# A change to a kernel

A Trainium2 kernel in raw Bass. Each change is traced through the code before it is run; then its result is given, and at the end why.

## The inputs

From the reference program:

~~~python
D_MODEL = 1024
BATCH = 1
SEQ = 512
DEPTH = 2
N_MIXERS = 2
RWKV_HEAD_SIZE = 64
RWKV_HEADS = D_MODEL // RWKV_HEAD_SIZE
DECAY_LORA = 64
AAA_LORA = 64
GATE_LORA = 160
GN_EPS = 64e-5
N_SHIFT_BRANCHES = 6
POOL_WINDOWS = (2, 4, 8, 16)
POOL_GROUPS = 4
POOL_GROUP_WIDTH = D_MODEL // POOL_GROUPS
PEER_HEADS = 8
N_KEYS = 128
N_EXPERTS = N_KEYS * N_KEYS
PEER_TOPK = 16
PEER_DK = 256
PEER_DK_HALF = PEER_DK // 2
PEER_BLOCK = 128
ALPHA = (2 * DEPTH) ** 0.25
BETA = (8 * DEPTH) ** -0.25
LN_EPS = 1e-5
N_MOD = 6
kernel_name = 'hybrid_rwkv7_pool_peer_deepnorm_adaln'
_drawn_inputs = setup_inputs
def setup_inputs(seed: int = 0) -> dict:
    key = jax.random.key(seed)
    ks = list(jax.random.split(key, 32))
    D = D_MODEL
    n_rwkv = (DEPTH + 1) // 2
    n_pool = DEPTH // 2
    H, N = RWKV_HEADS, RWKV_HEAD_SIZE
    return {
        'x': _normal(ks[0], (BATCH, SEQ, D), 1.0),
        'c': _normal(ks[1], (BATCH, D), 1.0),
        'ada_w': _normal(ks[2], (DEPTH, D, N_MOD * D), D ** -0.5),
        'ada_b': _normal(ks[3], (DEPTH, N_MOD * D), 0.02),
        'ln_g': 1.0 + _normal(ks[4], (DEPTH, 2, D), 0.05),
        'ln_b': _normal(ks[5], (DEPTH, 2, D), 0.02),
        'rw_mu': jax.random.uniform(ks[6], (n_rwkv, N_SHIFT_BRANCHES, D), jnp.float32),
        'rw_w_rkv': _normal(ks[7], (n_rwkv, 3, D, D), D ** -0.5),
        'rw_w0': jax.random.uniform(ks[8], (n_rwkv, D), jnp.float32, -6.0, -1.0),
        'rw_w1': _normal(ks[9], (n_rwkv, D, DECAY_LORA), 0.5 * D ** -0.5),
        'rw_w2': _normal(ks[10], (n_rwkv, DECAY_LORA, D), 0.5 * DECAY_LORA ** -0.5),
        'rw_a0': _normal(ks[11], (n_rwkv, D), 0.1),
        'rw_a1': _normal(ks[12], (n_rwkv, D, AAA_LORA), D ** -0.5),
        'rw_a2': _normal(ks[13], (n_rwkv, AAA_LORA, D), AAA_LORA ** -0.5),
        'rw_g1': _normal(ks[14], (n_rwkv, D, GATE_LORA), D ** -0.5),
        'rw_g2': _normal(ks[15], (n_rwkv, GATE_LORA, D), GATE_LORA ** -0.5),
        'rw_k_k': 0.85 + _normal(ks[16], (n_rwkv, D), 0.05),
        'rw_k_a': 1.0 + _normal(ks[17], (n_rwkv, D), 0.05),
        'rw_r_k': _normal(ks[18], (n_rwkv, H, N), 0.1),
        'rw_lnx_g': 1.0 + _normal(ks[19], (n_rwkv, D), 0.05),
        'rw_lnx_b': _normal(ks[20], (n_rwkv, D), 0.02),
        'rw_w_o': _normal(ks[21], (n_rwkv, D, D), BETA * D ** -0.5),
        'pl_w_in': _normal(ks[22], (n_pool, D, D), D ** -0.5),
        'pl_w_grp': _normal(ks[23], (n_pool, POOL_GROUPS, POOL_GROUP_WIDTH, POOL_GROUP_WIDTH), POOL_GROUP_WIDTH ** -0.5),
        'pl_scale': 1.0 + _normal(ks[24], (n_pool, D), 0.1),
        'pl_w_out': _normal(ks[25], (n_pool, D, D), BETA * D ** -0.5),
        'pe_w_q': _normal(ks[26], (DEPTH, D, PEER_HEADS * PEER_DK), D ** -0.5),
        'pe_keys': _normal(ks[27], (DEPTH, PEER_HEADS, 2, N_KEYS, PEER_DK_HALF), PEER_DK_HALF ** -0.5),
        'pe_u': _normal(ks[28], (DEPTH, N_EXPERTS, D), D ** -0.5),
        'pe_v': _normal(ks[29], (DEPTH, N_EXPERTS, D), BETA),
    }
def setup_inputs(seed=0):
    import zlib
    import numpy as np
    out = dict(_drawn_inputs(seed))
    spreads = {}
    factors = {'rw_w1': 2.95, 'rw_w2': 3.056, 'rw_a0': 3.197, 'rw_lnx_g': 3.126, 'rw_lnx_b': 4.54}
    for name, (base, spread) in spreads.items():
        noise = np.random.default_rng([zlib.crc32(name.encode()), seed]).standard_normal(out[name].shape)
        drawn = base * np.exp(spread * noise) if base else spread * noise
        out[name] = __import__('jax').numpy.asarray(drawn.astype(out[name].dtype))
    for name, factor in factors.items():
        out[name] = (out[name] * factor).astype(out[name].dtype)
    return out
~~~

## The kernel

This version passes the check below. Parts that the changes do not touch are left out, as marked.

~~~python
from contextlib import ExitStack
import concourse.bass as bass
from concourse import mybir
F32 = mybir.dt.float32
F32R = mybir.dt.float32r
U32 = mybir.dt.uint32
ALU = mybir.AluOpType
ACT = mybir.ActivationFunctionType
AX = mybir.AxisListType
P = 128
HEAD = 64
TOPK = 16
POOL_WINDOWS = (2, 4, 8, 16)
DEPTH = 2
# ... lines 15 to 17 left out
N_MOD = 6
# ... lines 19 to 21 left out
    def __init__(self, eng, sem, per=0):
        self.eng, self.sem, self.per, self.base, self.n, self.turn = eng, sem, per, 0, 0, None
# ... lines 24 to 41 left out
def signals(nc, ctx, prefix, made, last):
    def sem(name):
        made.append(nc.alloc_semaphore(prefix + name))
        return made[-1]
# ... lines 46 to 48 left out
    if last:
        ctx.callback(end)
    return sem
class Arena:
    def __init__(self, nc, prefix, offset, end):
        self.nc, self.prefix, self.offset, self.end = nc, prefix, offset, end
    def __call__(self, name, shape, dtype=F32):
# ... lines 56 to 60 left out
        assert self.offset <= self.end, f"{self.prefix}_{name} ends at {self.offset} of {self.end}"
# ... lines 62 to 64 left out
FIRST_MODS = 2
BESIDE_PRODUCTS = DEPTH * N_MOD - FIRST_MODS
# ... lines 67 to 69 left out
HALF_P = P // 2
def scan_views(held):
    at, views = 0, {}
    for name, n in (("masks", 4 * P), ("sums", 2 * P), ("eye", HALF_P), ("pairs", HALF_P), ("levels", SCAN_LEVELS * HALF_P),
                    ("spread", 8 * P)):
        views[name] = held[:, at:at + n]
        at += n
    return views
def turn_x(pe, const, x_sb, banks, x_loaded, x_turned, h_made):
    TT, KT = x_sb.shape[1], x_sb.shape[2] // P
    for k in range(KT):
        if k >= 2:
            pe.wait_ge(h_made, k - 1)
        for t in range(TT):
            if k == 0 and x_loaded is not None:
                pe.wait_ge(x_loaded[t], 16)
            mm = pe.transpose(banks[k % 2][:, t * P:(t + 1) * P], x_sb[:, t, k * P:(k + 1) * P], const["ident"][:])
        mm.then_inc(x_turned, 1)
def modulate(nc, dve, const, layer, which, banks, hT, at, x_turned, h_made):
    KT, S = hT.shape[1], 512
    for k in range(KT):
        dve.wait_ge(x_turned, k + 1)
        col = (layer * N_MOD + which) * KT + k
        shift, scale = const["modT"][:, col:col + 1], const["modT"][:, col + KT:col + KT + 1]
        nc.vector.tensor_scalar(hT[:, k, at:at + S], banks[k % 2][:, 0:S], scale, shift, ALU.mult,
                                ALU.add).then_inc(h_made, 1)
def phase_rwkv_products(nc, made, const, arena, rw, xT, p, cols_in, const_in, heads_in, scan_in, ada, mod_rows):
    with ExitStack() as ctx:
        sem = signals(nc, ctx, "rwp_", made, False)
        KT, S = xT.shape[1], xT.shape[2]
        D = KT * P
        TT = S // P
        HALF = D // 2
        DL, AL, GL = p["w1"].shape[1], p["a1"].shape[1], p["g1"].shape[1]
        GR = GL - P
        NH = D // HEAD
        modT, ones = const["modT"], const["ones"]
        cols = const["cols"]
        cond, biasT, raw = const["cond"], cols[:, AT_BIAS:COLS], const["mod_raw"]
        hT = arena("hT", [P, KT, S + 1])
        xs = arena("xs", [P, 2, KT, S])
        OWN, MORE = KT, TT
        w_own = arena("w", [P, OWN, D])
        w = [w_own[:, n] for n in range(OWN)] + [rw["s"][:, n] for n in range(MORE)]
        tw, ta, tg = arena("tw", [DL + 1, S]), arena("ta", [P, S]), arena("tg", [P, 2, S])
        sq, sig, mu1 = arena("sq", [P, 2, S]), arena("sig", [P, KT]), arena("mu1", [P, 48])
        mod_acc, to_sum, bias1 = arena("mod_acc", [P, D]), arena("to_sum", [P, KT, NH]), arena("bias1", [P, 2 * KT])
        held = rw["held"]
        w1 = held[:, 0:KT * DL].rearrange("p (k e) -> p k e", e=DL)
        a1 = held[:, KT * DL:KT * (DL + AL)].rearrange("p (k e) -> p k e", e=AL)
        g1 = held[:, KT * (DL + AL):KT * (DL + AL + GL)].rearrange("p (k e) -> p k e", e=GL)
        NF = 4
        first_w = [rw[n][:].rearrange("p k s -> p (k s)")[:, 2 * D * b:2 * D * b + 2 * D].rearrange("p (m k q) -> p m k q", m=2, q=P)
                   for n in ("kT", "aT") for b in range(2)]
        first_acc = [sq[:, b, 0:2 * P].rearrange("p (m q) -> p m q", q=P) for b in range(2)]
# ... lines 125 to 133 stand in the diff
        first_sums = [b[:, 0:2 * KT].rearrange("p (m k) -> p m k", k=KT) for b in (mod_bank, norm_bank)]
        cols_loaded, const_loaded, held_loaded = sem("cols_loaded"), sem("const_loaded"), sem("held_loaded")
        x_loaded = [sem(f"x{k}_loaded") for k in range(KT)]
        sig_made, cond_made, mu1_made = sem("sig"), sem("cond"), sem("mu1")
        first_loaded = [sem(f"first{n}_loaded") for n in range(NF)]
        first_step, first_summed = sem("first_step"), sem("first_summed")
# ... lines 140 to 145 stand in the diff
        part_made, xs_made, product_done, evacuated = sem("part_made"), sem("xs_made"), sem("product_done"), sem("evacuated")
        ta_padded = sem("ta_padded")
        sq_made, norm_step, norm_max, norm_root = sem("sq"), sem("norm_step"), sem("norm_max"), sem("norm_root")
        R0, K0, V0 = 0, KT, 2 * KT
        TW = V0 + RING
        V6 = TW + 1
        S0 = V6 + KT - RING
        TG = S0 + 2 * TT
        GA = TG + 2
        TA = GA + TT
        GB = TA + 1
        A0 = GB + TT
        END = A0 + KT
        xs_order = (0, 1, 2, 3, 5, 4)
        slot_of = {0: 0, 1: 1, 2: 0, 3: 1, 5: 1, 4: 0}
        free_after = {2: K0, 3: V0, 5: TW + 1, 4: S0}
        mods_after = {1: 2, 2: 4, 3: 3, 4: 1}
        assert sum(mods_after.values()) == BESIDE_PRODUCTS
# ... lines 164 to 167 left out
        def w_at(n, k):
            at = KT * n + k
            return at % (OWN + MORE), 16 * (at // (OWN + MORE) + 1)
        block = ctx.enter_context(nc.Block())
        @block.sync
        def _(sp):
            def load_first(k):
                if k >= NF:
                    sp.wait_ge(first_step, KT * (k - NF + 1))
                for m in range(2):
                    sp.dma_start(first_w[k % NF][:, m].rearrange("p k q -> p (k q)"), ada[m, k]).then_inc(first_loaded[k % NF], 16)
# ... lines 179 to 184 stand in the diff
            for k in range(KT):
                if k + 1 < KT:
                    load_first(k + 1)
                sp.dma_start(hT[:, k, 1:S + 1], xT[:, k]).then_inc(x_loaded[k], 16)
                load_w(0, k)
# ... lines 190 to 192 left out
            for t, name in ((w1, "w1"), (a1, "a1"), (g1, "g1")):
                sp.dma_start(t, p[name].rearrange("(k p) e -> p k e", p=P)).then_inc(lora_loaded, 16)
            sp.wait_ge(product_done, K0)
            for k in range(MORE, KT):
                load_w(1, k)
            for k in range(KT - MORE):
                load_w(2, k)
            sp.wait_ge(product_done, V0)
            for k in range(KT - MORE, KT):
# ... lines 202 to 209 stand in the diff
            sp.dma_start(mod_rows.rearrange("(m p) -> m p", p=P), raw_rows).then_inc(rows_stored, 16)
            sp.wait_ge(held_loaded, 16)
            sp.wait_ge(rows_stored, 16)
            sp.wait_ge(const_loaded, 32)
        @block.gpsimd
        def _(pool):
            nc.gpsimd.memset(ta[AL:P, :], 0.0).then_inc(ta_padded, 1)
            pool.wait_ge(first_step, KT * 6)
            for n in range(BESIDE_PRODUCTS * KT):
                ahead, slot = NM if n < NV else NG, mod_at(n)[0]
                if n >= ahead:
                    pool.wait_ge(mod_used, n - ahead + 1)
                pool.dma_start(mod_w[slot], ada[FIRST_MODS + n // KT, n % KT]).then_inc(mod_loaded[slot], 16)
        @block.vector
        def _(dve):
            v = nc.vector
            ch = Chain(dve, sem("dve"))
            v.memset(tw[DL:DL + 1, :], 1.0).then_inc(row_made, 1)
# ... lines 228 to 260 left out
            def shift_part(i, n, k):
                dve.wait_ge(h_made, k + 1)
                v.tensor_scalar(xs[:, slot_of[n], k], hT[:, k, 0:S], cols[:, n * KT + k:n * KT + k + 1], None,
                                ALU.mult).then_inc(part_made, 1)
            def own_part(i, n, k):
                dve.wait_ge(part_made, i * KT + k + 1)
                v.scalar_tensor_tensor(out=xs[:, slot_of[n], k], in0=hT[:, k, 1:S + 1], scalar=mu1[:, n * KT + k:n * KT + k + 1],
                                       in1=xs[:, slot_of[n], k], op0=ALU.mult, op1=ALU.add).then_inc(xs_made, 1)
            def add_mod(n):
                k, acc = n % KT, mod_sum[n // KT % 2]
                slot, loaded = mod_at(n)
                dve.wait_ge(mod_loaded[slot], loaded)
                if k == 0:
                    if n >= 2 * KT:
                        dve.wait_ge(mod_summed, n // KT - 1)
                    v.tensor_scalar(acc, mod_w[slot], cond[:, 0:1], None, ALU.mult).then_inc(mod_used, 1)
                else:
                    dve.wait_ge(mod_used, n)
                    v.scalar_tensor_tensor(out=acc, in0=mod_w[slot], scalar=cond[:, k:k + 1], in1=acc, op0=ALU.mult,
                                           op1=ALU.add).then_inc(mod_used, 1)
# ... lines 281 to 289 left out
            for i, n in enumerate(xs_order):
                if n in free_after:
                    dve.wait_ge(product_done, free_after[n])
# ... lines 293 to 298 left out
                if n == 3:
                    n16 = rw["n16"]
                    dve.wait_ge(norm_step, KT)
                    v.tensor_scalar(n16[:], norm_bank[0:NH, :], 1e-24, None, ALU.max).then_inc(norm_max, 1)
                for _ in range(mods_after.get(n, 0) * KT):
                    add_mod(mods)
# ... lines 305 to 311 stand in the diff
            dve.wait_ge(raw_made, 1)
            ch(v.tensor_copy(modT[:, two:], raw[:, two:]))
            for layer in range(DEPTH):
                for n in (1, 4):
                    m = layer * N_MOD + n
                    if m >= FIRST_MODS:
                        of_m = modT[:, m * KT:(m + 1) * KT]
                        ch(v.tensor_scalar(of_m, of_m, 1.0, None, ALU.add))
            dve.wait_ge(raw_turned, 1)
            v.tensor_copy(raw_rows, mod_bank[0:modT.shape[1], 0:P]).then_inc(rows_made, 1)
# ... lines 322 to 334 stand in the diff
                if k >= 2:
                    pe.wait_ge(raw_taken, k - 1)
                for m in range(2):
                    mm = pe.matmul(first_sums[k % 2][:, m, k:k + 1], first_acc[k % 2][:, m], ones[:, 0:1], start=True, stop=True)
                mm.then_inc(first_summed, 1)
            def room(n):
                if n >= RING:
                    pe.wait_ge(evacuated, n - RING + 1)
                return ring[n % RING]
            def product(width, terms):
                n = count[0]
                out = room(n)[0:width, :]
                for j, (lhsT, rhs) in enumerate(terms):
                    mm = pe.matmul(out, lhsT, rhs, start=(j == 0), stop=(j == len(terms) - 1))
                mm.then_inc(product_done, 1)
                count[0] += 1
            def term(n, k, m):
                at, _ = w_at(n, k)
                x = xs[:, slot_of[n], k]
                if n < 2:
                    return w[at][:, m * P:(m + 1) * P], x
                half, t = divmod(m, TT)
                return x[:, t * P:(t + 1) * P], w[at][:, half * HALF:(half + 1) * HALF]
            def step(n, k):
                at, loaded = w_at(n, k)
                pe.wait_ge(w_loaded[at], loaded)
                pe.wait_ge(xs_made, KT * n + k + 1)
                for m in range(RING):
                    out = room(KT * n + m) if k == 0 else ring[(KT * n + m) % RING]
                    mm = pe.matmul(out, *term(n, k, m), start=(k == 0), stop=(k == KT - 1), skip_group_check=True)
                    if k == KT - 1:
                        mm.then_inc(product_done, 1)
                        count[0] += 1
            def rest(n, m):
                product(P, [term(n, k, m) for k in range(KT)])
# ... lines 370 to 382 left out
            for k in range(KT):
                if (1, k) in sums_in:
                    sum_mod(sums_in[1, k])
# ... lines 386 to 392 left out
            sum_mod(2)
# ... lines 394 to 396 left out
            for k in range(KT):
                if (2, k) in sums_in:
                    sum_mod(sums_in[2, k])
# ... lines 400 to 402 left out
                    sum_squares(7)
            pe.wait_ge(lora_loaded, 48)
            pe.wait_ge(xs_made, 4 * KT)
            product(DL, [(w1[:, k], xs[:, slot_of[3], k]) for k in range(KT)])
            sum_mod(7)
# ... lines 408 to 414 stand in the diff
                for t in range(TT):
                    product(P, [(tw[:, t * P:(t + 1) * P], w2[:, half * HALF:(half + 1) * HALF])])
# ... lines 417 to 442 stand in the diff
                product(P, [(a2[:, m * P:(m + 1) * P], ta[:])])
            assert count[0] == END
        @block.scalar
        def _(act):
            def take(n, out, func, width=P, bias=0.0):
                act.wait_ge(product_done, n + 1)
                nc.scalar.activation(out, ring[n % RING][0:width, :], func, bias=bias).then_inc(evacuated, 1)
            def take_v(j):
# ... lines 451 to 456 stand in the diff
            act.wait_ge(cols_loaded, 16)
# ... lines 458 to 464 stand in the diff
                nc.scalar.activation(sq[:, m % 2], ring[(K0 + m) % RING], ACT.Square,
# ... lines 466 to 474 stand in the diff
            nc.scalar.activation(rw["n16"][:], rw["n16"][:], ACT.Sqrt).then_inc(norm_root, 1)
            for half in range(2):
# ... lines 477 to 488 stand in the diff
    return cols.unsqueeze(2).to_broadcast([P, cols.shape[1], n])
def phase_rwkv_scan(nc, made, const, arena, rw, p, D, S, w_o, w_out):
    with ExitStack() as ctx:
        sem = signals(nc, ctx, "scan_", made, True)
        KT, TT = D // P, S // P
        NH = D // HEAD
# ... lines 495 to 502 left out
        cols, ident = const["cols"], const["ident"]
        c_kk, c_ka, c_rk = cols[:, 64:72], cols[:, 72:80], cols[:, 80:88]
        held = scan_views(rw["held"])
        masks, pairs = held["masks"], held["pairs"]
        levels = held["levels"].rearrange("p (n q) -> p n q", q=H)
        n16, to_heads = rw["n16"], held["spread"][0:NH].rearrange("h (m q) -> h m q", q=P)
        half_of = [slice(0, H), slice(H, P)]
        other = [slice(H, P), slice(0, H)]
# ... lines 511 to 553 left out
        def where(K):
            return K % 2, K // 2, slice(RT * (K % 2), RT * (K % 2) + RT)
        def heads(t):
            return t.rearrange("p (h n) -> p h n", n=HEAD)
        def chunk(name, K):
            r, c, mine = where(K)
            return rw[name][:, mine, c * P:(c + 1) * P]
        def finish_y(eng, ch, K):
            r, c, mine = where(K)
            rd = slice(RD * r, RD * r + RD)
            ch(eng.tensor_tensor(heads(tb[:]), heads(rw["v"][:, c, rd]), spread(bonus[:, K % 3], HEAD), ALU.mult))
# ... lines 565 to 568 left out
            eng.tensor_tensor(rw["g"][:, c, rd], rw["g"][:, c, rd], yc[:], ALU.mult).then_inc(y_finished, 1)
# ... lines 570 to 579 left out
        def _(pool):
            g = nc.gpsimd
            ch = Chain(pool, sem("pool"))
            def prepare_keys(K):
# ... lines 584 to 586 left out
                for m in range(RT):
                    n = RT * r + m
                    ins = g.tensor_scalar(t0[:, m], rw["kT"][:, n, c * P:(c + 1) * P], c_kk[:, n:n + 1], None, ALU.mult)
# ... lines 590 to 594 left out
                    ins = g.tensor_scalar(factor[:, m], rw["aT"][:, n, c * P:(c + 1) * P], c_ka[:, n:n + 1], omka[:, n:n + 1],
                                          ALU.mult, ALU.add)
# ... lines 597 to 638 left out
                ch(v.tensor_tensor(t1[:], t0[:], chunk("aT", K), ALU.mult))
# ... lines 640 to 726 left out
        def _(act):
# ... lines 728 to 741 left out
            def take_d(K, n, s):
                act.wait_ge(d_done, STREAMS * (LV + 1) * K + STREAMS * n + (s + 1))
                mine = slice(SH * s, SH * s + SH)
                if n < LV:
                    a.activation(tt[:, :, mine], tB[s], ACT.Copy).then_inc(d_taken, 1)
# ... lines 747 to 749 left out
                a.activation(inv[H:P, mine, 0:H], tB[s][H:P, 1], ACT.Copy).then_inc(last_taken, 1)
            def round_wo(k):
                act.wait_ge(wo_loaded[k], 16)
                a.activation(w_o["hi"][:, k], w_o["raw"][:, k], ACT.Copy).then_inc(wo_rounded, 1)
# ... lines 754 to 756 left out
            def take_u(K):
                act.wait_ge(u_done, K + 1)
                a.activation(us[:], uB, ACT.Copy).then_inc(u_taken, 1)
            def take_nat(K, b):
                act.wait_ge(nat_done, 2 * K + (b + 1))
                a.activation(nat[:, b].rearrange("p m q -> p (m q)"), natB, ACT.Copy).then_inc(nat_taken, 1)
            def round(K, coming, past):
# ... lines 764 to 782 left out
                a.activation(qs[:], qB, ACT.Copy).then_inc(q_taken, 1)
                for s in range(STREAMS):
                    act.wait_ge(z6_done, STREAMS * K + (s + 1))
                    a.activation(zs[0:H, SH * s:SH * s + SH], zb[s][0:H], ACT.Copy).then_inc(z6_taken, 1)
                for s in range(STREAMS):
                    act.wait_ge(x_done, STREAMS * K + (s + 1))
                    a.activation(inv[H:P, SH * s:SH * s + SH, H:P], zb[s][H:P], ACT.Copy).then_inc(x_taken, 1)
# ... lines 790 to 801 left out
        def _(pe):
# ... lines 803 to 817 left out
            def sum_bonus(K):
# ... lines 819 to 822 left out
                for m in range(RT):
                    for h in range(2):
                        part = half_of[h]
                        mm = pe.matmul(bonB[part, 2 * m:2 * m + 2], rkp[:, m, part], rk_sum[:, RT * r + m], start=True, stop=True,
                                       skip_group_check=True)
# ... lines 828 to 836 left out
            def begin(K, s):
                pe.wait_ge(m4_made, RH * K + SH * (s + 1))
                for b in range(2):
                    pe.matmul(XY[s][:, b, 0:SH * H], identR[:], eyeR[:].rearrange("p i q -> p (i q)"), start=True, stop=False,
                              skip_group_check=True)
                pe.wait_ge(pm_made, STREAMS * K + (s + 1))
                for i in range(SH):
# ... lines 844 to 847 left out
                    for h in range(2):
                        part = half_of[h]
                        mm = pe.matmul(tB[s][other[h], 1, i], ident[part, part], pm[part, j], start=False, stop=True,
                                       skip_group_check=True)
                mm.then_inc(d_done, 1)
            def level(K, n):
                before = STREAMS * LV * K + STREAMS * n
                for s in range(STREAMS):
                    pe.wait_ge(d_taken, before + (s + 1))
                    for i in range(SH):
                        j = SH * s + i
                        for h in range(2):
                            part = half_of[h]
                            mm = pe.matmul(zb[s][other[h], i], m4[part, K % 2, j, part], tt[part, 0, j], start=True, stop=True,
                                           skip_group_check=True)
                    mm.then_inc(z_done, 1)
                for s in range(STREAMS):
                    pe.wait_ge(zs_made, before + (s + 1))
                    for i in range(SH):
                        j = SH * s + i
                        for h in range(2):
                            pe.matmul(tB[s][half_of[h], 0, i], tt[other[h], 1, j], zs[other[h], j], start=False, stop=True,
                                      skip_group_check=True)
                        for h in range(2):
                            mm = pe.matmul(tB[s][other[h], 1, i], zs[other[h], j], tt[other[h], 1, j], start=False, stop=True,
                                           skip_group_check=True)
                    mm.then_inc(d_done, 1)
            def join_lower(K):
                for s in range(STREAMS):
                    pe.wait_ge(last_taken, STREAMS * K + (s + 1))
                    for i in range(SH):
                        j = SH * s + i
                        mm = pe.matmul(zb[s][0:H, i], m4[0:H, K % 2, j, H:P], tt[0:H, 0, j], start=True, stop=True,
                                       skip_group_check=True)
# ... lines 882 to 889 left out
            def make_q(K):
# ... lines 891 to 894 left out
                for q in range(RT):
                    m = RT * r + q
                    for h in range(2):
                        pe.matmul(qB[other[h], q * P:(q + 1) * P], AR[:, m, 0, half_of[h]], state[:, m], start=True, stop=False,
                                  skip_group_check=True)
# ... lines 900 to 922 left out
            def make_y(K):
# ... lines 924 to 926 left out
                for q in range(RT):
                    m = RT * r + q
                    for h in range(2):
                        pe.matmul(yB[half_of[h], q * P:(q + 1) * P], AR[:, m, 1, half_of[h]], state[:, m], start=True, stop=False,
                                  skip_group_check=True)
                    for i in range(2):
                        j, lo = 2 * q + i, (2 * m + i) * HEAD
                        mine = slice(j * HEAD, (j + 1) * HEAD)
                        for h in range(2):
                            pe.matmul(yB[half_of[h], mine], m4[:, b, j, P + H * h:P + H * h + H], us[:, mine], start=False, stop=False,
                                      skip_group_check=True)
# ... lines 938 to 1008 left out
def load_norm_rows(sp, kept, layer, which, mod_rows, ln_g, ln_b, loaded):
    D = ln_g.shape[0]
# ... lines 1011 to 1019 left out
    v, D = nc.vector, nt["square"].shape[1]
# ... lines 1021 to 1027 left out
    a, D = nc.scalar, nt["square"].shape[1]
# ... lines 1029 to 1043 left out
def phase_mixer_out(nc, made, const, arena, kept, y_rows, w, x, load_norm):
    with ExitStack() as ctx:
        sem = signals(nc, ctx, "out0_", made, False)
        xt, gate, g_row, b_row = kept["x"], kept["gate"], kept["g_row"], kept["b_row"]
        TT, D = xt.shape[1], xt.shape[2]
        KT, S = D // P, TT * P
        nt = norm_tiles(arena, sem, D, TT)
        yhi, ylo = arena("yhi", [P, KT, S], F32R), arena("ylo", [P, KT, S], F32R)
        ps = ctx.enter_context(nc.psum_tensor("out0_ps", [P, 6, 512], F32))
# ... lines 1053 to 1066 left out
        def _(pe):
# ... lines 1068 to 1073 left out
            def add(t, k):
                ts = slice(t * P, (t + 1) * P)
                for half in range(2):
                    ds = slice(half * 512, (half + 1) * 512)
                    for n, (a, b) in enumerate(((yhi[:, k, ts], w["hi"][:, k, ds]), (yhi[:, k, ts], w["lo"][:, k, ds]),
                                                (ylo[:, k, ts], w["hi"][:, k, ds]))):
                        mm = pe.matmul(yb[t % 2][:, half], a, b, start=(k == 0 and n == 0), stop=(k == KT - 1 and n == 2),
                                       skip_group_check=True)
# ... lines 1082 to 1099 left out
        def _(act):
            for k in range(KT):
                act.wait_ge(turned, k + 1)
                nc.scalar.activation(yhi[:, k], tb[k % 2], ACT.Copy).then_inc(yhi_made, 1)
# ... lines 1104 to 1118 left out
def phase_pool_mixer(nc, made, const, arena, base, kept, w_in, load_norm, p):
    with ExitStack() as ctx:
        sem = signals(nc, ctx, "pool_", made, False)
        xt, gate, g_row, b_row = kept["x"], kept["gate"], kept["g_row"], kept["b_row"]
        TT, D = xt.shape[1], xt.shape[2]
        KT, S = D // P, TT * P
        GROUPS = len(POOL_WINDOWS)
# ... lines 1126 to 1141 left out
        ps = ctx.enter_context(nc.psum_tensor("pool_ps", [P, 8, 512], F32))
        ring, xb, cb = [ps[:, b] for b in range(KT)], [ps[:, 4], ps[:, 5]], ps[:, 6]
# ... lines 1144 to 1149 left out
        product_done, z_made, p_made = sem("product"), sem("z_made"), sem("p_made")
# ... lines 1151 to 1170 left out
        def _(pe):
# ... lines 1172 to 1177 left out
            def add_z(m, k):
                ms = slice(m * P, (m + 1) * P)
                for n, (a, b) in enumerate(((w_in["hi"][:, k, ms], hi[:, k]), (w_in["lo"][:, k, ms], hi[:, k]),
                                            (w_in["hi"][:, k, ms], lo[:, k]))):
                    mm = pe.matmul(ring[m], a, b, start=(k == 0 and n == 0), stop=(k == KT - 1 and n == 2),
                                   skip_group_check=True)
# ... lines 1184 to 1186 left out
            for k in range(KT):
# ... lines 1188 to 1190 left out
                for m in range(FIRST):
                    mm = add_z(m, k)
                    if k == KT - 1:
                        mm.then_inc(product_done, 1)
# ... lines 1195 to 1197 left out
            pe.transpose(cb[:, 0:KT], scale_rows[:], const["ident"][0:KT, 0:KT]).then_inc(scale_turned, 1)
            pe.wait_ge(scale_made, 1)
            for k in range(KT):
                for m in range(FIRST, KT):
                    mm = add_z(m, k)
                    if k == KT - 1:
                        mm.then_inc(product_done, 1)
# ... lines 1205 to 1207 left out
            for m in range(KT):
# ... lines 1209 to 1214 left out
                mm.then_inc(product_done, 1)
            for t in range(TT):
# ... lines 1217 to 1219 left out
                for k in range(KT):
# ... lines 1221 to 1225 left out
                    for half in range(2):
                        ds = slice(half * 512, (half + 1) * 512)
                        for n, (a, b) in enumerate(((hi[:, k, ts], whi[:, k, ds]), (hi[:, k, ts], wlo[:, k, ds]),
                                                    (lo[:, k, ts], whi[:, k, ds]))):
                            mm = pe.matmul(yb[t % 2][:, half], a, b, start=(k == 0 and n == 0), stop=(k == KT - 1 and n == 2),
                                           skip_group_check=True)
                mm.then_inc(y_done, 1)
        @block.scalar
        def _(act):
            a = nc.scalar
            for k in range(KT):
                act.wait_ge(h_made, k + 1)
                a.activation(hi[:, k], hT[:, k], ACT.Copy).then_inc(hi_made, 1)
            def take_z(m):
                act.wait_ge(product_done, m + 1)
                a.activation(zT[:, m, PAD:], ring[m], ACT.Copy).then_inc(z_made, 1)
            for m in range(FIRST):
                take_z(m)
            for k in range(KT - 1):
                act.wait_ge(w_loaded[k], 16)
                act.wait_ge(w_used, k + 1)
                a.activation(whi[:, k], w[:, k], ACT.Copy).then_inc(whi_made, 1)
# ... lines 1248 to 1250 left out
            a.activation(whi[:, KT - 1], w[:, KT - 1], ACT.Copy).then_inc(whi_made, 1)
            act.wait_ge(scale_made, 1)
            for m in range(KT):
                act.wait_ge(product_done, KT + m + 1)
                a.activation(hi[:, m], ring[m], ACT.Copy, scale=scale[:, m:m + 1]).then_inc(yhi_made, 1)
# ... lines 1256 to 1258 left out
        def _(dve):
# ... lines 1260 to 1289 left out
            for g, win in enumerate(POOL_WINDOWS):
# ... lines 1291 to 1300 left out
                src, dst, other, reach = zT[:, two], s_a, s_b, 1
                while reach < win:
                    ch(v.tensor_tensor(dst[:, :, PAD:], src[:, :, PAD:], src[:, :, PAD - reach:PAD + S - reach], ALU.add))
                    src, dst, other, reach = dst[:], other, dst, 2 * reach
# ... lines 1305 to 1321 left out
BLOCK_TILES = 16
NU, NH, NL = 6, 3, 4
# ... lines 1324 to 1332 left out
def phase_peer(nc, made, const, arena, kept, pe_t, name, layer, w_q, keysT, uT, u_rows, v_tab, v_rows, mod_rows, w_dram, gelu_dram,
               load_norm, dst, w_next=None):
    with ExitStack() as ctx:
        sem = signals(nc, ctx, name + "_", made, True)
        x_sb = kept["x"]
        TT, D = x_sb.shape[1], x_sb.shape[2]
        KT, S = D // P, TT * P
# ... lines 1340 to 1345 left out
        GROUPS = P // G
# ... lines 1347 to 1351 left out
        HALF, HALF_TILES, PIECES = GROUPS // 2, BLOCK_TILES // 2, 4
# ... lines 1353 to 1445 left out
        with nc.Block() as block:
            @block.sync
            def _(sp):
# ... lines 1449 to 1460 left out
                def store_piece(hh, n):
                    t, half = divmod(hh, 2)
                    rows_ = slice(n * (P // PIECES), (n + 1) * (P // PIECES))
                    sp.dma_start(w_dram[t, half, :, rows_].rearrange("j i t -> j (i t)"),
                                 wb[:, half, rows_].rearrange("p i t -> p (i t)")).then_inc(w_stored[half], 16)
# ... lines 1466 to 1480 left out
                for n in range(2):
                    at = (layer * N_MOD + 3 + n) * D
                    sp.dma_start(h_rows[n][:], mod_rows[at:at + D].partition_broadcast(P)).then_inc(h_rows_loaded, 16)
                for e in range(ET):
# ... lines 1485 to 1490 left out
                    if 1 <= hh <= 2 * DT and r < PIECES:
                        if r == 0:
                            sp.wait_ge(taken, HALF * hh)
                        store_piece(hh - 1, r)
                    if e == ET - NU:
                        for half in range(2):
                            sp.wait_ge(w_stored[half], 16 * PIECES * DT)
# ... lines 1498 to 1516 left out
                if dst is not None:
                    for i, t in enumerate((GT, 0, 1, 2)):
                        sp.wait_ge(nt["normed"], i + 1)
                        sp.dma_start(rows(dst)[:, t], x_sb[:, t]).then_inc(stored, 16)
                    sp.wait_ge(stored, 16 * TT)
            @block.tensor
            def _(pe):
                turn_x(pe, const, x_sb, ub, None, x_turned, h_made)
                pe.wait_ge(h_made, KT)
                def query(n):
# ... lines 1527 to 1529 left out
                    for s in range(2):
                        cs = slice(s * P, (s + 1) * P)
# ... lines 1532 to 1618 left out
            def _(act):
                a = nc.scalar
                def tile_step(e):
# ... lines 1622 to 1626 left out
                    if n < ET:
                        act.wait_ge(u_loaded[n % NU], 16 * (n // NU) + 16)
                        a.activation(uhi[:, n % NH], u[:, n % NU], ACT.Copy).then_inc(uhi_made, 1)
                def take_query(n):
                    for s in range(2):
                        act.wait_ge(q_done, 2 * n + (s + 1))
                        a.activation(qT[:, n % 2, s], qb[s], ACT.Copy).then_inc(q_taken, 1)
                def take_scores(n):
                    for s in range(2):
# ... lines 1636 to 1638 left out
                        a.activation(sc[:, s], sb[s], ACT.Copy).then_inc(s_taken, 1)
                def round_query(n, half):
# ... lines 1641 to 1646 left out
                    a.activation(whi[:, n % 2, ks].rearrange("p k e -> p (k e)"), wq[:, n % 2, ks].rearrange("p k e -> p (k e)"),
                                 ACT.Copy).then_inc(whi_made, 1)
                def take_group(n):
# ... lines 1650 to 1653 left out
                    a.activation(wb[:, hh % 2, :, q * G:(q + 1) * G], hb[n % 2].rearrange("p t i -> p i t"), ACT.Copy).then_inc(taken, 1)
                def take_v(q, turns, e):
# ... lines 1656 to 1658 left out
                    a.activation(vhi[:, q % NH], vr[:, q % NU], ACT.Copy).then_inc(vhi_made, 1)
                def take_p(q, e):
# ... lines 1661 to 1663 left out
                    a.activation(phi[:, q % NH], pf[q % NH], ACT.Copy).then_inc(phi_made, 1)
                def round_next(k):
                    if w_next is not None:
                        act.wait_ge(next_loaded[k], 16)
                        a.activation(next_hi[:, k], next_raw[:, k], ACT.Copy).then_inc(next_rounded, 1)
# ... lines 1669 to 1906 left out
def hybrid_trunk(nc, x, xT, ada, ln_g, ln_b, cols_in, const_in, heads_in, scan_in, rw_w_rkv, rw_w0, rw_w1, rw_w2, rw_a1, rw_a2,
# ... lines 1908 to 1910 left out
    S, D = x.shape
    KT, TT = D // P, S // P
# ... lines 1913 to 1919 left out
    const = dict(made=made, ident=made[:, 0:P], ones=made[:, P:2 * P], iota=made[:, 2 * P:3 * P],
# ... lines 1921 to 1927 left out
    rw = {n: rwa(n, [P, KT, S]) for n in ("rT", "kT", "aT")}
    rw.update({n: rwa(n, [P, TT, D]) for n in ("s", "v", "g")})
    rw.update(n16=rwa("n16", [D // HEAD, S]), held=rwa("held", [P, 2304]))
    pr = dict(w0=rw_w0[0], w_rkv=rw_w_rkv[0], w1=rw_w1[0], w2=rw_w2[0], a1=rw_a1[0],
              a2=rw_a2[0], g1=rw_g1[0], g2=rw_g2[0], lnx_g=rw_lnx_g[0], lnx_b=rw_lnx_b[0])
# ... lines 1933 to 1944 left out
    def peer(layer, dst, w_next=None):
# ... lines 1946 to 1955 left out
def constants(np):
    p, q = np.arange(P)[:, None], np.arange(P)[None, :]
    half, j = p % HALF_P, np.arange(HALF_P)[None, :]
# ... lines 1959 to 1970 left out
def laid_out(np, inputs):
# ... lines 1972 to 1982 left out
    L, D, _ = w_q.shape
# ... lines 1984 to 2004 left out
~~~

## The check

Each version is built for the chip and then run in the instruction-level simulator with its race detector on. The run must end, and the outputs must be finite and agree with the reference within bounds. A version can fail by a data race, a semaphore race, a deadlock, NaN or inf, wrong values, a read of memory that it has not written, or a refusal by the build. The simulator fills memory that was never written with NaN and refuses most reads of bytes that still belong to an earlier tile.

## Change 1, to the kernel above

~~~diff
--- before.py
+++ after.py
@@ -125,9 +125,14 @@
         NG, NV = TT, 5 * KT
         mod_w = [rw[n][:, t] for n in ("g", "v") for t in range(NG)]
         NM = len(mod_w)
-        mod_sum = [mod_acc[:], rw["aT"][:].rearrange("p k s -> p (k s)")[:, 0:D]]
+        beside = rw["aT"][:].rearrange("p k s -> p (k s)")
+        mod_sum = [mod_acc[:], beside[:, 0:D]]
+        QUARTER = D // 4
+        mod_out = [beside[:, D + QUARTER * b:D + QUARTER * (b + 1)] for b in range(2)]
+        mod_row = beside[0:BESIDE_PRODUCTS * KT, D + 2 * QUARTER:D + 2 * QUARTER + P]
         raw_rows = sq[0:modT.shape[1], 0, 0:P]
-        w2, a2, g2a, g2b = w[0][0:DL + 1, :], w[1], w[2], w[3][0:GR, :]
+        w2, a2, g2a, g2b = w[0][0:DL + 1, :], w[1], w[2], w[3]
+        quarter = [slice(GR * q, GR * (q + 1)) for q in range(P // GR)]
         RING = 6
         ps = ctx.enter_context(nc.psum_tensor("rwp_ps", [P, 8, 512], F32))
         ring, mod_bank, norm_bank = [ps[:, b] for b in range(RING)], ps[:, 6], ps[:, 7]
@@ -140,6 +145,7 @@
         raw_taken, shifts_made = sem("raw_taken"), sem("shifts")
         mod_loaded = [sem(f"mod{n}_loaded") for n in range(NM)]
         mod_used, mod_summed, raw_made = sem("mod_used"), sem("mod_summed"), sem("raw_made")
+        mod_taken, mod_gathered, mod_turned = sem("mod_taken"), [sem(f"mod_gathered{b}") for b in range(2)], sem("mod_turned")
         raw_turned, rows_made, rows_stored = sem("raw_turned"), sem("rows_made"), sem("rows_stored")
         h_made, pad_made, row_made = sem("h_made"), sem("pad_made"), sem("row_made")
         w_loaded, lora_loaded, low_loaded = [sem(f"w{n}_loaded") for n in range(OWN + MORE)], sem("lora_loaded"), sem("low_loaded")
@@ -179,6 +185,13 @@
             def load_w(n, k):
                 slot, _ = w_at(n, k)
                 sp.dma_start(w[slot], p["w_rkv"][n][k * P:(k + 1) * P, :]).then_inc(w_loaded[slot], 16)
+            def gather_mod(n):
+                sp.wait_ge(mod_taken, n + 1)
+                if n >= 2:
+                    sp.wait_ge(mod_gathered[n % 2], 32 * (n // 2))
+                for c in range(2):
+                    sp.dma_start(mod_row[n * KT + c:n * KT + c + KT - 1:2],
+                                 mod_out[n % 2][0:P:GR, c * P:(c + 1) * P]).then_inc(mod_gathered[n % 2], 16)
             sp.dma_start(cols[:], cols_in).then_inc(cols_loaded, 16)
             load_first(0)
             sp.dma_start(const["made"][:], const_in).then_inc(const_loaded, 16)
@@ -202,8 +215,10 @@
                 load_w(2, k)
             sp.dma_start(w2[0:DL], p["w2"]).then_inc(low_loaded, 16)
             sp.dma_start(w2[DL:DL + 1], p["w0"].rearrange("(a d) -> a d", a=1)).then_inc(low_loaded, 16)
-            for dst, s in ((a2[0:AL, :], p["a2"]), (g2a, p["g2"][0:P, :]), (g2b, p["g2"][P:GL, :])):
+            for dst, s in ((a2[0:AL, :], p["a2"]), (g2a, p["g2"][0:P, :]), *((g2b[q], p["g2"][P:GL, :]) for q in quarter)):
                 sp.dma_start(dst, s).then_inc(low_loaded, 16)
+            for n in range(BESIDE_PRODUCTS):
+                gather_mod(n)
             sp.wait_ge(product_done, TA + 1)
             sp.dma_start(held[:, 0:scan_in.shape[1]], scan_in).then_inc(held_loaded, 16)
             sp.wait_ge(rows_made, 1)
@@ -305,7 +320,7 @@
                     mods += 1
             dve.wait_ge(norm_root, 1)
             ch(v.reciprocal(n16[:], n16[:]))
-            dve.wait_ge(mod_summed, BESIDE_PRODUCTS)
+            dve.wait_ge(mod_turned, 1)
             two = FIRST_MODS * KT
             ch(v.tensor_copy(raw[:, two:], mod_bank[:, 0:BESIDE_PRODUCTS * KT]))
             v.tensor_tensor(raw[:], raw[:], biasT, ALU.add).then_inc(raw_made, 1)
@@ -322,13 +337,13 @@
         @block.tensor
         def _(pe):
             count = [0]
-            def sum_column(n, k):
-                return pe.matmul(mod_bank[:, n * KT + k:n * KT + k + 1], mod_sum[n % 2][:, k * P:(k + 1) * P], ones[:, 0:1],
-                                 start=True, stop=True)
             def sum_mod(n):
                 pe.wait_ge(mod_used, KT * (n + 1))
-                for k in range(KT):
-                    mm = sum_column(n, k)
+                if n >= 2:
+                    pe.wait_ge(mod_taken, n - 1)
+                for q in range(4):
+                    mm = pe.matmul(mod_bank[quarter[q], QUARTER * (n % 2):QUARTER * (n % 2 + 1)], ones[:, 0:GR],
+                                   mod_sum[n % 2][:, QUARTER * q:QUARTER * (q + 1)], start=True, stop=True, skip_group_check=True)
                 mm.then_inc(mod_summed, 1)
             def sum_first(k):
                 pe.wait_ge(first_step, KT * (k + 1))
@@ -408,7 +423,7 @@
             rest(2, 6)
             rest(2, 7)
             assert count[0] == S0
-            pe.wait_ge(low_loaded, 16 * 5)
+            pe.wait_ge(low_loaded, 16 * 8)
             pe.wait_ge(row_made, 1)
             pe.wait_ge(evacuated, TW + 1)
             for half in range(2):
@@ -417,26 +432,35 @@
             pe.wait_ge(xs_made, 5 * KT)
             product(P, [(g1[:, k, 0:P], xs[:, slot_of[5], k]) for k in range(KT)])
             sum_mod(8)
-            product(GR, [(g1[:, k, P:GL], xs[:, slot_of[5], k]) for k in range(KT)])
+            out = room(TG + 1)
+            for k in range(KT):
+                for q in quarter:
+                    mm = pe.matmul(out[q], g1[:, k, P:GL], xs[:, slot_of[5], k], start=(k == 0), stop=(k == KT - 1),
+                                   skip_group_check=True)
+            mm.then_inc(product_done, 1)
+            count[0] += 1
             def gates(half):
+                cs, at = slice(half * HALF, (half + 1) * HALF), (GA, GB)[half]
                 for t in range(TT):
-                    cs = slice(half * HALF, (half + 1) * HALF)
-                    product(P, [(tg[:, 0, t * P:(t + 1) * P], g2a[:, cs]), (tg[0:GR, 1, t * P:(t + 1) * P], g2b[:, cs])])
+                    pe.matmul(room(at + t), tg[:, 0, t * P:(t + 1) * P], g2a[:, cs], start=True, stop=False, skip_group_check=True)
+                for t in range(TT):
+                    pe.matmul(ring[(at + t) % RING], tg[quarter[t], 1, t * P:(t + 1) * P], g2b[quarter[t], cs], start=False, stop=True,
+                              skip_group_check=True).then_inc(product_done, 1)
+                count[0] += TT
             pe.wait_ge(evacuated, TG + 2)
             gates(0)
             pe.wait_ge(xs_made, 6 * KT)
-            pe.wait_ge(mod_used, KT * 10)
-            for k in range(KT):
-                mm = pe.matmul(room(TA)[0:AL, :] if k == 0 else ring[TA % RING][0:AL, :], a1[:, k], xs[:, slot_of[4], k],
-                               start=(k == 0), stop=(k == KT - 1), skip_group_check=True)
-                last = sum_column(9, k)
-            mm.then_inc(product_done, 1)
-            count[0] += 1
-            last.then_inc(mod_summed, 1)
+            sum_mod(9)
+            product(AL, [(a1[:, k], xs[:, slot_of[4], k]) for k in range(KT)])
             gates(1)
             pe.wait_ge(evacuated, TA + 1)
             pe.wait_ge(ta_padded, 1)
             for m in range(KT):
+                if m == 0:
+                    for b in range(2):
+                        pe.wait_ge(mod_gathered[b], 16 * BESIDE_PRODUCTS)
+                    rows_in = BESIDE_PRODUCTS * KT
+                    pe.transpose(mod_bank[:, 0:rows_in], mod_row, const["ident"][0:rows_in, 0:rows_in]).then_inc(mod_turned, 1)
                 if m == KT // 2:
                     pe.wait_ge(raw_made, 1)
                     pe.transpose(mod_bank[0:modT.shape[1], 0:P], raw[:], const["ident"][:]).then_inc(raw_turned, 1)
@@ -451,6 +475,12 @@
                 half, t = divmod(j, TT)
                 n = V0 + j if j < RING else V6 + j - RING
                 take(n, rw["v"][:, t, half * HALF:(half + 1) * HALF], ACT.Copy)
+            def take_mod(n):
+                act.wait_ge(mod_summed, n + 1)
+                if n >= 2:
+                    act.wait_ge(mod_gathered[n % 2], 32 * (n // 2))
+                nc.scalar.activation(mod_out[n % 2], mod_bank[:, QUARTER * (n % 2):QUARTER * (n % 2 + 1)],
+                                     ACT.Copy).then_inc(mod_taken, 1)
             def take_gates(half):
                 for t in range(TT):
                     take((GA, GB)[half] + t, rw["g"][:, t, half * HALF:(half + 1) * HALF], ACT.Copy)
@@ -458,7 +488,11 @@
             nc.scalar.activation(sig[:], cols[:, AT_COND:AT_BIAS], ACT.Sigmoid).then_inc(sig_made, 1)
             for m in range(KT):
                 take(R0 + m, rw["rT"][:, m], ACT.Copy)
+            take_mod(0)
+            take_mod(1)
             for m in range(KT):
+                if m == KT - 1:
+                    take_mod(2)
                 act.wait_ge(product_done, K0 + m + 1)
                 if m >= 2:
                     act.wait_ge(norm_step, m - 1)
@@ -466,9 +500,12 @@
                                      scale=cols[:, 64 + m:65 + m]).then_inc(sq_made, 1)
                 take(K0 + m, rw["kT"][:, m], ACT.Copy)
             act.wait_ge(mod_used, NV)
+            for n in range(3, 7):
+                take_mod(n)
             for j in range(RING):
                 take_v(j)
             take(TW, tw[0:DL], ACT.Tanh, DL)
+            take_mod(7)
             for j in range(RING, KT):
                 take_v(j)
             act.wait_ge(norm_max, 1)
@@ -477,12 +514,14 @@
                 for t in range(TT):
                     take(S0 + half * TT + t, rw["s"][:, t, half * HALF:(half + 1) * HALF], ACT.Sigmoid)
             take(TG, tg[:, 0], ACT.Sigmoid)
-            take(TG + 1, tg[0:GR, 1], ACT.Sigmoid, GR)
+            take_mod(8)
+            take(TG + 1, tg[:, 1], ACT.Sigmoid)
+            take_mod(9)
             act.wait_ge(mod_used, BESIDE_PRODUCTS * KT)
             take_gates(0)
             take(TA, ta[0:AL], ACT.Copy, AL)
             take_gates(1)
-            act.wait_ge(mod_summed, BESIDE_PRODUCTS)
+            act.wait_ge(mod_turned, 1)
             for m in range(KT):
                 take(A0 + m, rw["aT"][:, m], ACT.Sigmoid, bias=cols[:, 56 + m:57 + m])
 def spread(cols, n):
~~~

### Trace

1. The hunks in order.
 - Views in `rw["aT"]`: `mod_out` (two of 256 columns), `mod_row` (80 rows × 128); `g2b` becomes all of `w[3]`; `quarter` is four slices of 32 partitions.
 - Semaphores `mod_taken`, `mod_gathered[0..1]`, `mod_turned`.
 - SP: `gather_mod`, two DMAs per modulation; four copies of the last 32 rows of g2; ten gathers before the `held` load.
 - DVE: `mod_turned` replaces `mod_summed`.
 - PE: `sum_mod` makes four [32, 256] matmuls into half of `mod_bank`; `low_loaded` count 16 * 8; the TG+1 product repeats over quarters; gates use row tiles; a transpose of `mod_row`.
 - ACT: `take_mod` at several places; `tg[:, 1]` is taken whole; `mod_turned` is awaited before `aT`.

2. Sizes. GL = 160, so GR = 32 and `quarter` is 0, 32, 64, 96. BESIDE_PRODUCTS = 10, KT = 8, `rows_in` = 80. `aT` has 8 × 512 = 4096 columns per partition: `mod_sum[1]` 0..1023, `mod_out` 1024..1279 and 1280..1535, `mod_row` 1536..1663. These are disjoint. `first_w` used the same bytes earlier; `sum_first` waits `first_step` for each k on the PE, and the path from there through `mod_summed` to ACT precedes the first `mod_out` write.

3. Is the gathered layout right? With `ones[:, 0:GR]` stationary, quarter q gets the column sums of `mod_sum` 256q..256q+255, repeated on 32 partitions. `mod_out[...][0:P:GR, c * P:(c + 1) * P]` takes partitions 0, 32, 64, 96. For n = 0, c = 1 the destination is rows 1:8:2, that is 1, 3, 5, 7, which is chunk 2q + c. For n = 9, c = 0 it is 72, 74, 76, 78. All 80 rows are filled, and the transpose gives column n * KT + k, as before.

4. Do the DMA counts work? Each parity receives 5 × 2 × 16 = 160, equal to `16 * BESIDE_PRODUCTS`. `gather_mod(2)` waits 32 before adding more, `gather_mod(8)` waits 128, so full pairs are never mixed. `take_mod(8)` also waits 128 before overwriting `mod_out[0]`. The Trainium skill's DMA page says only the full count means landed data; these are full counts. `low_loaded`: w2, w0, a2, g2a and four quarters give 8 × 16.

5. Can SP and ACT block each other? `take_mod(2)`, at m = 7 of the K loop, waits gather 0, which SP issues after `product_done` 16. Product 15 needs `room(15)`, evacuated 10; ACT has 15 evacuated by then, so the PE finishes it. `sum_mod(2)` needs `mod_taken` 1 only, and `mod_taken` 1 precedes the K loop on ACT. For `take_mod(6)` before `take_v(0)`: the V ring needs evacuations up to 16, already given, and DVE's sixth modulation follows `norm_step` 8, which comes from squares already taken. The contents of `sums_in` are left out, but sums 3 to 6 must fall before the printed `sum_mod(7)`. `take_mod(7)` waits 96 on parity 1, from gathers 1, 3, 5, all behind earlier takes. `take_mod(9)` precedes `take_gates(0)`; `sum_mod(9)` needs `mod_taken` 8, given earlier, and gates(0) needs room up to TG evacuated. No cycle appears.

6. Gates and TG+1. The four column tiles write disjoint quadrants of one ring bank, each starting its own accumulation at k = 0. `tg[:, 1]` then holds four copies. Row tile t reads `tg[quarter[t], 1]` and `g2b[quarter[t]]`, both starting at partition 32t, and writes bank (at + t) % 6; four consecutive t use four banks. The skill's PSUM page forbids different row tiles in one bank at once; these differ. Starts at 0, 32, 64 and 96 are the positions the skill's tensor page names. Closed.

7. `mod_bank` is one bank, `ps[:, 6]`. `sum_mod(n)` writes columns 256 * (n % 2) in all four quadrants, and `take_mod(n)` reads the same columns on 128 partitions. Same-half reuse is guarded: `sum_mod(n)` waits `mod_taken` n - 1, so take n - 2 is complete. What orders `sum_mod(n)` against `take_mod(n - 1)`, which reads the other half of that bank?

8. First trip, n = 1. ACT: `act.wait_ge(mod_summed, 1)`, then it reads columns 0..255. PE: `pe.wait_ge(mod_used, 16)`, with no `mod_taken` wait since n < 2, then it writes columns 256..511. `take_mod(0)` depends on R products and on `mod_summed` 1; `sum_mod(1)` depends on DVE. Neither waits for the other.

9. Middle trip, n = 5. PE waits `mod_used` 48 and `mod_taken` 4, so take 3 is done. `take_mod(4)` on ACT needs `mod_summed` 5 and `mod_gathered[0]` 64. `sum_mod(5)` may start the moment take 3 ends, exactly when `take_mod(4)` may read. No edge separates them. Last trip, n = 9: PE waits `mod_taken` 8, so take 7; `take_mod(8)` follows `take(TG)` on ACT, and the PE's `evacuated` TG + 2 wait before gates(0) includes `take(TG + 1)`, issued after `take_mod(8)`. ACT is strict FIFO by the skill, so that trip is nearly closed, but the earlier trips are not.

10. Does disjoint addressing save it? The skill's PSUM page says a TensorE write and a ScalarE read on the same bank and quadrant collide even at disjoint columns, and that the hardware does not arbitrate. Halves of one bank are therefore no double buffer. The old code let nobody read `mod_bank` during the sums, since DVE waited for all ten; the removed wait carried that separation, and the first sums alternate two banks.

11. The tail: the transpose into `mod_bank` waits all gathers, which follow take 9; DVE reads after `mod_turned`; the raw transpose waits `raw_made`. Ordered.

12. Weighing: data, counts and progress close. The unguarded accesses are the PE write of one half of `mod_bank` beside the ACT read of the other, open from n = 1 through the middle trips. A PSUM bank conflict is the likeliest first failure; the remaining doubt is whether the run treats disjoint halves of a bank as conflicting.

Verdict before the run: it fails with a data race (chance of passing: 29 in 100).

### Result

The version failed with a data race.

~~~text
PsumBankConflict: PSUM bank conflict (core 0): PE WRITE(rwp_ps) and the earlier Activation READ(rwp_ps) both use PSUM bank 6, partitions 0-31, and nothing orders them: the earlier instruction is Activation instruction #10 and engine PE is only synchronized with Activation instructions through #9.
Prior Instruction I-1522 : ACT Activation wait:S[rwp_mod_summed]>=1 out=[dt.float32@rw_aT_56_set+1024:[[4096, 128], [1, 256]]] in=[dt.float32@rwp_ps_set+3072:[[4096, 128], [1, 256]], 0, 1, 0] func=ActivationFunctionType.Copy  update:S[rwp_mod_taken]++1
Current Instruction I-1179 :  PE Matmult wait:S[rwp_mod_used]>=16 out=[dt.float32@rwp_ps_set+3328:[[4096, 32], [1, 256]]] in=[dt.float32@rw_aT_56_set:[[4096, 128], [1, 256]], dt.float32@const_made_49_set+128:[[384, 128], [1, 32]]] start_tensor_calc=True stop_tensor_calc=True tile_size=(128, 32) tile_position=(0, 0) 
~~~

## Trying a fix

Steps 7 and 8 found it: Activation #10 is `take_mod(0)`, reading bank 6 after `rwp_mod_summed` 1. I-1179 is `sum_mod(1)`, with `rwp_mod_used` 16 and PE synchronized only through #9. `sum_mod(n)` must await `mod_taken` n, as no ring bank is spare.

~~~diff
--- before.py
+++ after.py
@@ -340,6 +340,6 @@
             def sum_mod(n):
                 pe.wait_ge(mod_used, KT * (n + 1))
-                if n >= 2:
-                    pe.wait_ge(mod_taken, n - 1)
+                if n >= 1:
+                    pe.wait_ge(mod_taken, n)
                 for q in range(4):
                     mm = pe.matmul(mod_bank[quarter[q], QUARTER * (n % 2):QUARTER * (n % 2 + 1)], ones[:, 0:GR],
~~~

Each sum now follows the previous `take_mod`, while the existing wait on `mod_summed` orders the other direction, so the bank has one user. The risk is deadlock: `sum_mod(3)` needs `take_mod(2)`, which needs product 15 and earlier squares. `room(21)` already needs that take through evacuation 16, so a cycle is unlikely, although `sums_in` is left out. Later gathers rest on earlier takes. A fault hidden in the gates or gathered rows remains possible. Chance of passing: 79 in 100.

The patched version passed the check.

The pass confirms that ordering each sum behind the preceding take removes the conflict, and that the deadlock which the forecast weighed, resting on the left-out `sums_in`, does not occur; the patched version was not run on a chip. The patch cures the fault. It gives up filling one half of `mod_bank` beside the draining of the other and keeps the rest. For sums 7 to 9 other waits already carried the order.

## Why change 1 failed

The deciding rule is in the message and the Trainium skill's PSUM page: two engines on one bank and quadrant collide even at disjoint columns, raising `PSUM_COLLISION` and corrupting data. Before the change `sum_column` also wrote this bank, but nobody read those sums until `dve.wait_ge(mod_summed, BESIDE_PRODUCTS)`. A chip would be harmed whenever the accesses overlap in time; not run there.

The trace in hindsight. The forecast before the run was right. Steps 8 and 10 decided it. Step 9's "the earlier trips are not" is too wide: `sum_mod(7)` follows product TW = 22, whose `room` needs `evacuated` 17, past `take_mod(6)`; `sum_mod(8)` follows product 33, needing `evacuated` 28, past `take_mod(7)`. Both are closed. Step 5's "sixth modulation follows `norm_step` 8" miscounts: 2 + 4 modulations come before that wait, so it is the seventh, index 6. Whether the trips from n = 2 to n = 6, which steps 9 and 12 take as open, were all open rests on left-out lines; the message shows n = 1. The first result settles step 12's doubt: disjoint halves of a bank do conflict. The patched version's pass agrees with step 11 that the tail is ordered.

To carry over. When a change double-buffers between halves of one PSUM bank, check that any two accesses by different engines to the same bank and quadrant are ordered, one way or the other, even when they use different halves, since ordering is needed per bank and quadrant, not per column range.
